# A change to a kernel

A Trainium2 kernel in raw Bass. Each change is traced through the code before it is run; then its result is given, and at the end why.

## The inputs

From the reference program:

~~~python
D_MODEL = 1024
BATCH = 1
SEQ = 512
DEPTH = 4
N_MIXERS = 3
N_A = (DEPTH + 2) // 3
N_B = (DEPTH + 1) // 3
N_C = DEPTH // 3
D_RNN = 1280
A_HEADS = 16
A_HEAD_DIM = D_RNN // A_HEADS
A_CONV = 4
LRU_C = 8.0
D_SGU = D_MODEL
SGU_CHUNK = 128
SGU_GROUPS = 8
SGU_GROUP_DIM = D_SGU // SGU_GROUPS
D_CONV = D_MODEL
C_CONV = 3
D_FF = 4 * D_MODEL
EPS = 1e-6
DEPTH_2 = 1
HEAD_DIM = 64
RWKV_HEADS = 16
RWKV_DIM = RWKV_HEADS * HEAD_DIM
DECAY_LORA = 64
AAA_LORA = 64
GATE_LORA = 160
GN_EPS = HEAD_DIM * 1e-5
RWKV_IN = 3 * RWKV_DIM + DECAY_LORA + AAA_LORA + GATE_LORA
DIL_GROUPS = ((128, 1), (512, 4), (2048, 16))
HEADS_PER_GROUP = 4
ATTN_HEADS = 3 * HEADS_PER_GROUP
ATTN_DIM = ATTN_HEADS * HEAD_DIM
ATTN_OUT_DIM = HEADS_PER_GROUP * HEAD_DIM
IN_SPLITS = (RWKV_DIM, RWKV_DIM, RWKV_DIM, DECAY_LORA, AAA_LORA, GATE_LORA,
             ATTN_DIM, ATTN_DIM, ATTN_DIM, D_MODEL, D_MODEL)
N_IN = RWKV_IN + 3 * ATTN_DIM + 2 * D_MODEL
MEM_LEN = 256
XATTN_HEADS = 4
def setup_inputs(seed=0):
    out = dict(first_inputs(seed))
    for name, value in second_inputs(seed + 1).items():
        if name != "x":
            out[name + "_2"] = value
    return out
def setup_inputs(seed=0):
    import zlib
    import numpy as np
    out = dict(_drawn_inputs(seed))
    spreads = {}
    factors = {'a_gate_a_b': 3.317,
     'norm_mix_g_2': 4.253,
     'a0_2': 4.094,
     'gn_w_2': 8.0,
     'gn_b_2': 8.0,
     'norm_x_g_2': 8.0,
     'norm_mem_g_2': 8.0,
     'norm_ffn_g_2': 11.236,
     'norm_final_g_2': 7.452}
    for name, (base, spread) in spreads.items():
        noise = np.random.default_rng([zlib.crc32(name.encode()), seed]).standard_normal(out[name].shape)
        drawn = base * np.exp(spread * noise) if base else spread * noise
        out[name] = __import__('jax').numpy.asarray(drawn.astype(out[name].dtype))
    for name, factor in factors.items():
        out[name] = (out[name] * factor).astype(out[name].dtype)
    return out
~~~

## The kernel

This version passes the check below. Parts that the changes do not touch are left out, as marked.

~~~python
import math
from contextlib import ExitStack
import concourse.bass as bass
from concourse import mybir
ALU = mybir.AluOpType
ACT = mybir.ActivationFunctionType
AX = mybir.AxisListType
F32 = mybir.dt.float32
F32R = mybir.dt.float32r
P = 128
T = 512
D = 1024
ND = D // P
FF = 4 * D
DRNN = 1280
NR = DRNN // P
HDA = 80
# ... lines 18 to 20 left out
CH = 64
# ... lines 22 to 26 left out
BAND = [(i, o) for o in range(5) for i in range(o * P // HDA * HDA // P, -(-(-(-(o + 1) * P // HDA) * HDA) // P))]
class Stage:
    def __init__(self, name, w, groups, upg, kb, col, row0=0, rhs="x", kind="plain", period=None, swap=False,
                 n=T, only1=False, hook=False):
        self.name, self.w, self.groups, self.upg, self.kb, self.col, self.row0 = name, w, groups, upg, kb, col, row0
        self.rhs, self.kind, self.period, self.swap, self.n, self.only1, self.hook = rhs, kind, period, swap, n, only1, hook
class At:
    def __init__(self, st, i, c, half):
        self.j, self.st, self.c, self.i, self.half_i = i + c, st, c, i, half
    def unit(self, s):
        return self.i * self.st.upg + (self.st.u0 + self.c * self.st.upg + s)
# ... lines 38 to 41 left out
    def group(self):
        return self.i + (self.st.g0 + self.c)
    def pair(self):
        return (self.st.g0 + self.c) % 2
# ... lines 46 to 60 left out
def build(nc, a, out):
# ... lines 62 to 82 left out
    ident = pers("ident", [P, P])
    ones = pers("ones", [P, P])
    headones = pers("headones", [P, P])
    rs = pers("rs", [P, T])
    acc = pers("acc", [P, T])
    tmp = pers("tmp", [P, 2, T + 8])
    hf = pers("hf", [P, 2, T])
    sq = hf
    sd = hf
    prm = [pers(f"prm{i}", [P, P]) for i in range(4)]
    small = pers("small", [P, 64])
# ... lines 94 to 99 left out
    def at(name, kib, shape, dt=F32, base_at=None):
        n = 4
        for s in shape[1:]:
            n *= s
        off = (ARENA if base_at is None else base_at) + int(kib * KIB)
        assert base_at is not None or off + n <= LIMIT, (name, off + n, LIMIT)
        return nc.alloc_sbuf_tensor_at(name, shape, dt, offset=off)
    hh = at("hh", 0, [P, 16, T], F32R)
    hl = at("hl", 32, [P, 16, T], F32R)
    yh = at("yh", 40, [P, NR, T], F32R)
    yl = at("yl", 60, [P, NR, T], F32R)
    xtok = at("xtok", 0, [P, 4, D])
    rows = at("rows", 16, [P, 4, P])
    acc1 = at("acc1", 92, [P, T])
    ga = at("ga", 0, [P, NR, T])
    xc = at("xc", 20, [P, NR, T])
    ra = at("ra", 40, [P, NR, T])
    ig = at("ig", 60, [P, NR, T])
# ... lines 118 to 129 stand in the diff
    qT = at("qT", 0, [P, 6, T])
    kT = at("kT", 12, [P, 6, T])
    vt = at("vt", 24, [P, 4, 768])
    dist = at("dist", 36, [P, 9, P])
    sc = at("sc", 41, [P, 3, 768])
    pt = at("pt", 50, [P, 2, 6, P])
    I32 = mybir.dt.int32
# ... lines 137 to 186 left out
    ps = [ctx.enter_context(nc.psum_tensor(f"ps{i}", [P, T], F32)) for i in range(8)]
# ... lines 188 to 195 left out
    units = sem("units_multiplied")
    evac = sem("tiles_evacuated")
    acted = sem("tiles_acted")
    pooled = sem("pool_done")
    squared = sem("squares_ready")
    split = sem("operands_split")
    ssum = sem("square_sums")
    rooted = sem("roots_ready")
    chain = sem("vector_chain")
    S = {}
    def s(name):
        if name not in S:
            S[name] = sem(name)
        return S[name]
    stages = {}
    order = []
    count = dict(u=0, g=0, a=0, q=0, t=0, n=0)
    def stage(name, *args, **kw):
        st = Stage(name, *args, **kw)
        st.u0, st.g0, st.a0, st.q0, st.t0, st.n0 = (count[k] for k in "ugaqtn")
        st.norm = (count["q"], count["n"] - 1)
        back = {"x": ND, "h": 16, "y": 5 * st.upg if st.upg == 2 else ND, "m": None, "g": None}[st.rhs]
        st.need0 = count["t"] - back if (st.hook or st.rhs in "hy") and back else None
# ... lines 219 to 225 stand in the diff
        count["u"] += st.groups * st.upg
        count["g"] += st.groups
        count["a"] += {"relu": tiles, "fin": tiles, "gelu": tiles, "gelusq": tiles, "sigm": tiles, "spill": tiles, "y": tiles}.get(st.kind, 0) + kw.get("extra_a", 0)
        count["q"] += {"relu": tiles, "fin": tiles + 1, "last": tiles + 1, "gelusq": tiles + 1}.get(st.kind, 0)
        count["t"] += {"relu": tiles, "fin": tiles}.get(st.kind, 0)
        count["n"] += {"fin": 1, "last": 1, "gelusq": 1}.get(st.kind, 0)
        if st.nosplit:
            st.kind = "fin"
        stages[name] = st
        order.append(st)
        return st
    def tiles_split(name, n):
        stages[name] = (count["t"], count["a"])
        count["t"] += n
        count["a"] += n
    lin = lambda c0: (lambda j: j * 256 + c0)
    def norm_from_pool(name):
        stages[name] = (count["q"], count["n"], count["a"], count["t"])
# ... lines 244 to 248 left out
    G_MIX, G_MLP, G_FIN, G_B, G_MIX2, G_X, G_MEM, G_FFN, G_FIN2 = 0, 32, 64, 72, 80, 88, 96, 104, 112
    G_MID, G_SQ = 120, 100
    gain = lambda c: (0, c)
    def mlp(name, w1, w2, g):
        for h in range(2):
            stage(f"{name}_up{h}", w1, 8, 1, 8, lin(h * 2048), kind="relu", hook=h == 0)
            stage(f"{name}_down{h}", w2, 4, 2, 8, lin(0), row0=h * 16, rhs="h", kind="fin" if h else "resid")
            stages[f"{name}_down{h}"].gain = g
    for l in range(4):
        kind, j = l % 3, l // 3
        if kind == 0:
            w = a["a_w_in"][j]
            stage(f"l{l}_branch", w, 5, 1, 8, lin(DRNN), kind="conv4", hook=True)
            stage(f"l{l}_gate", w, 5, 1, 8, lin(0), kind="agate")
# ... lines 263 to 271 stand in the diff
            tiles_split(f"l{l}_mix", ND)
            stage(f"l{l}_out", a["c_w_out"][0], 4, 1, 8, lin(0), rhs="y", kind="fin")
        stages[f"l{l}_out"].gain = G_MLP + 8 * l
        mlp(f"l{l}_mlp", a["mlp_w1"][l], a["mlp_w2"][l], G_MIX + 8 * (l + 1) if l < 3 else None)
        if l == 3:
            stages["l3_mlp_down1"].gain = G_MID
    w2nd = a["w_in_2"][0]
    Q0 = 3 * D + 288
    stage("q", w2nd, 3, 1, 8, lin(Q0), kind="scale", hook=True)
    stage("k", w2nd, 3, 1, 8, lin(Q0 + 768), kind="scale")
    stage("v", w2nd, 3, 1, 8, lin(Q0 + 1536), kind="tok", swap=True)
    stage("memk", a["xa_wkv_2"][0], 4, 1, 8, lin(0), rhs="m", kind="memk", n=MEM)
    stage("memv", a["xa_wkv_2"][0], 4, 1, 8, lin(D), rhs="m", kind="memv", swap=True)
    stage("gates", w2nd, 6, 1, 8, lin(Q0 + 2304), kind="spill").first = 0
# ... lines 286 to 310 left out
    def sp_stage(sp, st):
        def body(p, first):
            for su in range(st.upg):
                w, r, kb, c = weights(st, p.j, su)
# ... lines 315 to 318 left out
                sp.wait_ge(lower, p.unit(su) + 1)
# ... lines 320 to 323 left out
                sp.dma_start(raw[:, p.slot(su), 0:kb], src).then_inc(landed[p.slot(su)], 16)
        run_groups(sp, st, body)
    def act_split(act, p, su):
        act.wait_ge(landed[p.slot(su)], p.turn(su) * 16 + 16)
        act.wait_ge(units, p.unit(su) + 1)
# ... lines 329 to 332 left out
        nc.scalar.activation(wh[:, p.slot(su), 0:n], raw[:, p.slot(su), 0:n], ACT.Copy).then_inc(upper, 1)
    def dve_split(dve, p, su):
        dve.wait_ge(upper, p.unit(su) + 1)
        n = rows_of(p.unit(su))
        nc.vector.tensor_tensor(wl[:, p.slot(su), 0:n], raw[:, p.slot(su), 0:n], wh[:, p.slot(su), 0:n],
                                ALU.subtract).then_inc(lower, 1)
# ... lines 339 to 343 left out
    def pe_stage(pe, st):
        operands = srcs[st.rhs]
        need = (lambda k: st.need0 + k + 1) if st.need0 is not None else None
        def body(p, first):
            banks = [ps[2 * p.pair()], ps[2 * p.pair() + 1]]
            ops = operands
            pe.wait_ge(evac, p.group() * 2 + 2)
            for su in range(st.upg):
                slot = p.slot(su)
                kb = st.kb if st.kind != "merge" else (2, 8)[p.c // 4]
                pe.wait_ge(lower, p.unit(su) + 3)
                k0 = su * kb
                terms = ((wh, 0), (wh, 1), (wl, 0))
                if st.swap:
                    nt = 4 if st.rhs == "x" else 2
                    for tt in range(nt):
                        bank = banks[tt // (nt // 2)]
                        o = bank[:, tt % (nt // 2) * 256:tt % (nt // 2) * 256 + 256]
                        for k in range(kb):
                            if need and tt == 0 and p.c == 0:
                                pe.wait_ge(split, need(k))
# ... lines 365 to 367 left out
                    last.then_inc(units, 1)
                    continue
                mts = (1,) if st.kind == "lora" and p.c == 1 else (0, 1)
                for k in range(kb):
# ... lines 372 to 379 left out
                    if st.kind == "g2":
                        pe.wait_ge(s("side_split"), k + 1)
                        at_ = slice(96 * k, P)
                    if need and (p.c < 1 or st.kind == "merge" and p.c == 4) and not (st.kind == "merge" and p.c < 4):
                        pe.wait_ge(split, need(kk))
# ... lines 385 to 387 left out
                        pe_pairs_within(pe, p.c)
                    if st.name == "gates2" and k == 4:
                        pe_pairs_within(pe, 12 + p.c)
                    for mt in mts:
                        for n_, (wt, oi) in enumerate(terms):
                            last = nc.tensor.matmul(banks[mt][:, 0:st.n], wt[at_, slot, k, mt * P:mt * P + P],
                                                    ops[oi][at_, kk, 0:st.n],
# ... lines 395 to 400 stand in the diff
                    pe.wait_ge(s("mid_summed"), ND)
                    nc.tensor.matmul(ps[5][:], ones[:], acc1[:], start=True, stop=True).then_inc(s("mid_sums"), 1)
            if st.kind == "rkv":
# ... lines 404 to 409 stand in the diff
        pe.wait_ge(pooled, n[0])
        nc.tensor.matmul(ps[4][:], ones[:], acc[:], start=True, stop=True).then_inc(ssum, 1)
    def act_norm(act, n, eps=0):
        act.wait_ge(ssum, n[1] + 1)
        nc.scalar.activation(sd[:, 0], ps[4][:], ACT.Sqrt, scale=1.0 / D, bias=small[:, eps:eps + 1]).then_inc(rooted, 1)
    def dve_norm(dve, n):
        dve.wait_ge(rooted, n[1] + 1)
        link(nc.vector.reciprocal(rs[:], sd[:, 0]))
# ... lines 418 to 422 left out
    def col(k, c):
        return prm[k][:, c:c + 1]
# ... lines 425 to 429 left out
        return prm[0][:, bass.ds(t + st.gain, 1)]
    def act_stage(act, st, dest=None, fn=None, custom=None):
        def body(p, first):
            split_next(act_split, act, p, st)
            if first and st.name == "q":
                act_norm(act, st.norm, 2)
# ... lines 436 to 441 stand in the diff
            for mt in range(2):
                t = p.j * 2 + mt
                if custom or st.kind in ("scale", "resid", "conv4", "tok", "memk", "memv", "g2"):
                    continue
                act.wait_ge(evac, p.group() * 2 + 5 + mt)
                if st.kind in ("fin", "gelusq"):
                    act.wait_ge(pooled, p.i * 2 + (st.q0 + 2 * p.c + mt))
                act.wait_ge(evac, 1)
                if st.kind == "relu":
                    nc.scalar.activation(hh[:, bass.ds(t, 1)], tmp[:, mt:mt + 1, 0:T], ACT.Square).then_inc(acted, 1)
                elif st.kind == "fin":
                    if st.classes:
                        if t >= 2:
                            act.wait_ge(s("mid_summed"), t - 1)
                        nc.scalar.activation(in_classes(xh[:, t]), by4(x[:, t]), ACT.Copy, scale=col(0, G_MID + t)).then_inc(acted, 1)
                        nc.scalar.activation(in_classes(tmp[:, mt, 0:T]), by4(x[:, t]), ACT.Square)
                        nc.scalar.activation(in_classes(sq[:, mt]), by4(x[:, t]), ACT.Square, scale=col(1, G_SQ + t)).then_inc(squared, 1)
                        continue
                    if not st.nosplit:
                        nc.scalar.activation(xh[:, bass.ds(t, 1)], x[:, bass.ds(t, 1)], ACT.Copy,
                                             scale=gaincol(st, t)).then_inc(acted, 1)
                    nc.scalar.activation(sq[:, mt:mt + 1], x[:, bass.ds(t, 1)], ACT.Square).then_inc(squared, 1)
                elif st.kind == "gelusq":
                    nc.scalar.activation(dest[:, bass.ds(t, 1)], tmp[:, mt:mt + 1, 0:T], fn).then_inc(acted, 1)
                    act.wait_ge(acted, p.i * 2 + (st.a0 + 2 * p.c + mt + 3))
                    nc.scalar.activation(sq[:, mt:mt + 1], dest[:, bass.ds(t, 1)], ACT.Square).then_inc(squared, 1)
                elif st.kind in ("gelu", "sigm"):
                    nc.scalar.activation(dest[:, bass.ds(t, 1)], tmp[:, mt:mt + 1, 0:T], fn).then_inc(acted, 1)
        run_groups(act, st, body)
    def pool_stage(pool, st):
        if st.kind not in ("relu", "fin", "gelusq"):
            return
        if st.kind in ("fin", "gelusq"):
            pool_norm_start(pool, st.n0)
        def body(p, first):
            for mt in range(2):
                if st.kind == "relu":
                    pool.wait_ge(evac, p.group() * 2 + 5 + mt)
                    nc.gpsimd.tensor_tensor(hf[:, mt], tmp[:, mt, 0:T], tmp[:, mt, 0:T], ALU.mult).then_inc(pooled, 1)
                else:
                    pool.wait_ge(squared, p.i * 2 + (st.s0 + 2 * p.c + mt + 1))
                    pool.wait_ge(pooled, p.i * 2 + (st.q0 + 2 * p.c + mt + 1))
                    if st.classes:
                        t = p.j * 2 + mt
                        nc.gpsimd.tensor_tensor(acc[:], acc[:], sq[:, mt], ALU.add).then_inc(pooled, 1)
                        if t:
                            pool.wait_ge(s("mid_summed"), t)
                            nc.gpsimd.tensor_tensor(acc1[:], acc1[:], tmp[:, mt, 0:T], ALU.add).then_inc(s("mid_summed"), 1)
                        else:
                            nc.gpsimd.tensor_copy(acc1[:], tmp[:, mt, 0:T]).then_inc(s("mid_summed"), 1)
                        continue
                    nc.gpsimd.tensor_tensor(acc[:], acc[:], sq[:, mt], ALU.add).then_inc(pooled, 1)
        run_groups(pool, st, body)
    def pool_norm_start(pool, n):
        if n:
            pool.wait_ge(ssum, n)
        nc.gpsimd.memset(acc[:], 0.0).then_inc(pooled, 1)
# ... lines 499 to 504 stand in the diff
                    dve.wait_ge(s("mid_root"), 1)
                    nc.vector.reciprocal(acc1[:], acc1[:]).then_inc(s("mid_vector"), 1)
            if early:
                early(p)
            dve.wait_ge(units, p.unit(st.upg - 1) + 3)
            b = 2 * p.pair()
            t0 = p.j * 2
            if custom:
                custom(p, b)
            elif st.kind == "relu":
                for mt in range(2):
                    nc.vector.scalar_tensor_tensor(out=tmp[:, mt, 0:T], in0=ps[b + mt][:], scalar=0.0, in1=rs[:],
                                                   op0=ALU.max, op1=ALU.mult).then_inc(evac, 1)
                for mt in range(2):
                    dve.wait_ge(acted, p.i * 2 + (st.a0 + 2 * p.c + mt + 3))
                    dve.wait_ge(pooled, p.i * 2 + (st.q0 + 2 * p.c + mt + 1))
                    t = t0 + mt
                    nc.vector.tensor_tensor(hl[:, bass.ds(t, 1)], hf[:, mt:mt + 1], hh[:, bass.ds(t, 1)],
                                            ALU.subtract).then_inc(split, 1)
            elif st.kind in ("resid", "fin"):
                for mt in range(2):
                    xt = x[:, bass.ds(t0 + mt, 1)]
                    nc.vector.tensor_tensor(xt, xt, ps[b + mt][:].rearrange("p (a n) -> p a n", a=1),
                                            ALU.add).then_inc(evac, 1)
                if st.kind == "fin" and not st.nosplit:
                    for mt in range(2):
                        t = t0 + mt
                        dve.wait_ge(acted, p.i * 2 + (st.a0 + 2 * p.c + mt + 3))
                        if st.classes:
                            nc.vector.scalar_tensor_tensor(out=in_classes(xl[:, t]), in0=by4(x[:, t]), scalar=col(0, G_MID + t),
                                                           in1=in_classes(xh[:, t]), op0=ALU.mult, op1=ALU.subtract).then_inc(split, 1)
                            continue
                        nc.vector.scalar_tensor_tensor(out=xl[:, bass.ds(t, 1)], in0=x[:, bass.ds(t, 1)],
                                                       scalar=gaincol(st, t), in1=xh[:, bass.ds(t, 1)],
                                                       op0=ALU.mult, op1=ALU.subtract).then_inc(split, 1)
            elif st.kind in ("gelu", "sigm", "gelusq", "spill"):
                for mt in range(2):
                    dve.wait_ge(acted, p.i * 2 + (st.a0 + 2 * p.c + mt + 1))
                    nc.vector.tensor_tensor(tmp[:, mt, 0:T], ps[b + mt][:], rs[:], ALU.mult).then_inc(evac, 1)
            elif st.kind == "scale":
                for mt in range(2):
                    nc.vector.tensor_tensor(dest[:, bass.ds(t0 + mt, 1)],
                                            ps[b + mt][:].rearrange("p (a n) -> p a n", a=1),
                                            rs[:].rearrange("p (a n) -> p a n", a=1), ALU.mult).then_inc(evac, 1)
# ... lines 549 to 576 left out
    def pool_init(pool):
        pool.sem_inc(lower, 2)
        pool.sem_inc(units, 2)
        pool.sem_inc(evac, 4)
# ... lines 581 to 618 left out
    def act_resplit(act, norm, g, first):
        q0, n, a0, _ = norm
# ... lines 621 to 645 left out
    def act_init(act):
# ... lines 647 to 651 left out
        nc.scalar.activation(small[:, 24:44], small[:, 4:24], ACT.Exp, scale=-1.0).then_inc(s("lambda_exp"), 1)
    def dve_softplus(dve):
# ... lines 654 to 672 left out
        nc.vector.tensor_copy(small[:, 4:5], q[:, 0:1]).then_inc(s("lambda_abs"), 1)
# ... lines 674 to 683 left out
    def act_upper(act, name, t, f, src=None, to=None):
        act.wait_ge(s(name + "_y"), src if src is not None else t + 1)
        nc.scalar.activation((yh if to is None else to)[:, t], f, ACT.Copy).then_inc(acted, 1)
    def dve_lower_y(dve, name, t, f):
        dve.wait_ge(acted, stages[name][1] + t + 3)
        nc.vector.tensor_tensor(yl[:, t], f, yh[:, t], ALU.subtract).then_inc(split, 1)
    def done(l):
        return NR * (l // 3)
    def pool_a(pool, l):
        n = f"l{l}"
        for grp in range(2):
            for o in range(5):
                if grp:
                    pool.wait_ge(s("a_band"), done(l) + o + 1)
                mine = [b for b, (_, oo) in enumerate(BAND) if oo == o]
                bs = slice(mine[0], mine[-1] + 1)
                pool.dma_start(gw[:, bs], a["gate_band"][l // 3, grp, :, bs]).then_inc(s(f"gates_landed{o}"), 16)
        for t in range(NR):
            pool.wait_ge(s("a_gates"), 2 * done(l) + 2 * t + 2)
            nc.gpsimd.tensor_tensor(ig[:, t], ig[:, t], xc[:, t], ALU.mult).then_inc(s("a_gated"), 1)
    def dve_conv4(l):
        n, j = f"l{l}", l // 3
        def custom(p, b):
# ... lines 707 to 709 left out
            for mt in range(2):
                t = 2 * p.j + mt
                w = lambda k: col(1, CONVW + (j * 4 + k) * NR + t)
                nc.vector.tensor_tensor(xpad[:, mt, 3:3 + T], ps[b + mt][:], rs[:], ALU.mult).then_inc(evac, 1)
                nc.vector.wait_ge(evac, p.group() * 2 + 5 + mt)
                link(nc.vector.tensor_scalar(xc[:, t], xpad[:, mt, 3:3 + T], w(3), col(1, CONVB + j * NR + t), ALU.mult, ALU.add))
                for k in (2, 1):
                    link(nc.vector.scalar_tensor_tensor(out=xc[:, t], in0=xpad[:, mt, k:k + T], scalar=w(k), in1=xc[:, t],
                                                        op0=ALU.mult, op1=ALU.add))
                nc.vector.scalar_tensor_tensor(out=xc[:, t], in0=xpad[:, mt, 0:T], scalar=w(0), in1=xc[:, t],
                                               op0=ALU.mult, op1=ALU.add).then_inc(s("a_xc"), 1)
                nc.vector.wait_ge(s("a_xc"), done(l) + t + 1)
        return custom
    def pe_a(pe, l):
        n = f"l{l}"
        for t in range(NR):
            grp, o = t // 5, t % 5
            pe.wait_ge(s(f"gates_landed{o}"), 16 * (2 * (l // 3) + grp + 1))
# ... lines 728 to 747 stand in the diff
        for t0 in range(0, NR, 2):
            for t in (t0, t0 + 1):
                act.wait_ge(s("a_band"), done(l) + t + 1)
                b = 4 + 2 * (t % 2)
                nc.scalar.activation(ra[:, t], ps[b][:], ACT.Sigmoid, bias=col(2, GAB + j * NR + t)).then_inc(s("a_gates"), 1)
                nc.scalar.activation(ig[:, t], ps[b + 1][:], ACT.Sigmoid, bias=col(2, GXB + j * NR + t)).then_inc(s("a_gates"), 1)
            if t0 == 0:
                act.wait_ge(s("lambda_abs"), 2)
            for t in (t0, t0 + 1):
                act.wait_ge(s("a_gates"), 2 * done(l) + 2 * t + 2)
                k = j * NR + t
                alink(nc.scalar.activation(th[:, t], ra[:, t], ACT.Tanh, scale=c8[:, 1, k:k + 1]))
                nc.scalar.activation(ra[:, t], ra[:, t], ACT.Exp, scale=c8[:, 0, k:k + 1]).then_inc(s("a_exp"), 1)
        for t in range(NR):
            act.wait_ge(s("a_var"), done(l) + t + 1)
            nc.scalar.activation(th[:, t], th[:, t], ACT.Sqrt).then_inc(s("a_root"), 1)
    def dve_a(dve, l):
        n = f"l{l}"
        for t in range(NR):
            dve.wait_ge(s("a_exp"), done(l) + t + 1)
            link(nc.vector.tensor_tensor(tmp[:, t % 2, 0:T], ra[:, t], ra[:, t], ALU.mult))
            nc.vector.scalar_tensor_tensor(out=th[:, t], in0=tmp[:, t % 2, 0:T], scalar=1.0, in1=th[:, t],
                                           op0=ALU.add, op1=ALU.mult).then_inc(s("a_var"), 1)
        for t in range(NR):
            dve.wait_ge(s("a_root"), done(l) + t + 1)
            dve.wait_ge(s("a_gated"), done(l) + t + 1)
            nc.vector.tensor_tensor(ig[:, t], th[:, t], ig[:, t], ALU.mult).then_inc(s("a_u"), 1)
    def act_gate(l):
        n = f"l{l}"
        def custom(p):
            for mt in range(2):
                t = 2 * p.j + mt
                nc.scalar.wait_ge(evac, p.group() * 2 + 5 + mt)
                nc.scalar.activation(ga[:, t], tmp[:, mt, 0:T], ACT.Gelu_apprx_tanh).then_inc(s("a_gelu"), 1)
# ... lines 782 to 788 left out
    def dve_gate(l):
        n = f"l{l}"
        def outputs(ts):
            for t in ts:
                nc.vector.wait_ge(s("a_gelu"), done(l) + t + 1)
                nc.vector.wait_ge(s("a_h"), done(l) + t + 1)
                nc.vector.tensor_tensor(ga[:, t], xc[:, t], ga[:, t], ALU.mult).then_inc(s("a_y"), 1)
# ... lines 796 to 798 left out
        def custom(p, b):
            j = p.j
            for mt in range(2):
                if j:
                    nc.vector.wait_ge(s("a_gelu"), done(l) + 2 * j - 1 + mt)
                nc.vector.tensor_tensor(tmp[:, mt, 0:T], ps[b + mt][:], rs[:], ALU.mult).then_inc(evac, 1)
            if j:
                outputs((2 * j - 2, 2 * j - 1))
            for t in (2 * j, 2 * j + 1):
                nc.vector.wait_ge(s("a_u"), done(l) + t + 1)
                nc.vector.tensor_tensor_scan(xc[:, t], ra[:, t], ig[:, t], 0.0, ALU.mult, ALU.add).then_inc(s("a_h"), 1)
            if j:
                lowers((2 * j - 2, 2 * j - 1))
            if j == 4:
                outputs((8, 9))
                lowers((8, 9))
# ... lines 815 to 876 stand in the diff
            for mt in range(2):
                link(nc.vector.memset(pc[:, mt, 0:2], 0.0))
        for mt in range(2):
            t = t0 + mt
            w = lambda k: col(2, CCONV + k * 8 + t)
            if which == 0:
                nc.vector.tensor_tensor(gcs[:, mt], ps[b + mt][:], rs[:], ALU.mult).then_inc(evac, 1)
            elif which == 1:
                nc.vector.tensor_tensor(tmp[:, mt, 0:T], ps[b + mt][:], rs[:], ALU.mult).then_inc(evac, 1)
                nc.vector.wait_ge(evac, p.group() * 2 + 5 + mt)
                link(nc.vector.tensor_tensor(pc[:, mt, 2:2 + T], tmp[:, mt, 0:T], gcs[:, mt], ALU.mult))
# ... lines 888 to 891 left out
            else:
                nc.vector.tensor_tensor(tmp[:, mt, 0:T], ps[b + mt][:], rs[:], ALU.mult).then_inc(evac, 1)
                nc.vector.wait_ge(evac, p.group() * 2 + 5 + mt)
                nc.vector.tensor_tensor(cv[:, mt], cv[:, mt], tmp[:, mt, 0:T], ALU.mult).then_inc(s("l2_y"), 1)
# ... lines 896 to 909 left out
        for n_, delta in enumerate(range(3, -4, -1)):
# ... lines 911 to 926 left out
    def dve_tok(p, b):
        for tt in range(4):
            ins = nc.vector.tensor_scalar(vt[:, tt, p.j * 256:p.j * 256 + 256], ps[b + tt // 2][:, tt % 2 * 256:tt % 2 * 256 + 256],
                                          rscol[:, tt:tt + 1], None, ALU.mult)
            if tt % 2:
                ins.then_inc(evac, 1)
        dve_attn_scores(nc.vector, after_group(G["v"], p.c))
    def pe_rscol(pe):
        pe.wait_ge(evac, stages["q"].g0 * 2 + 6)
        pe.wait_ge(s("mid_root"), 1)
        for tt in range(4):
# ... lines 938 to 1019 left out
    def act_attn_slot(act, k):
        if 0 <= k < NCOMBO:
            r = k % 3
            act.wait_ge(s("at_max"), k + 1)
            act.activation(sc[:, r], sc[:, r], ACT.Exp, scale=0.125,
                           bias=stat[:, 3 + r:4 + r], accum_out=den[:, r:r + 1]).then_inc(s("at_exp"), 1)
# ... lines 1026 to 1034 left out
    def dve_before(st):
        def early(p):
# ... lines 1037 to 1049 left out
        for mt in range(2):
# ... lines 1051 to 1062 left out
        for mt in range(2):
# ... lines 1064 to 1082 left out
        for mt in range(2):
# ... lines 1084 to 1110 left out
        for mt, m, d in zip(mts, mu, dests):
# ... lines 1112 to 1114 left out
        for mt in mts:
            nc.vector.tensor_tensor(by4(tmp[:, mt, 1:T + 1]), in_classes(ps[b + mt][:]), in_classes(rs[:]), ALU.mult).then_inc(evac, 1)
    def shift_end(n0, mts, mu, dests, done):
        for e, (mt, m, d) in enumerate(zip(mts, mu, dests)):
# ... lines 1119 to 1155 left out
        which, jj = c % 3, c // 3
# ... lines 1157 to 1214 left out
        act.activation(t5, t2, ACT.Exp, scale=-LOG_DECAY).then_inc(s("pair_exp"), 1)
        act.wait_ge(s("pair_exp"), 2 * q + 1)
        act.activation(t2, t2, ACT.Exp, scale=LOG_DECAY).then_inc(s("pair_exp"), 1)
# ... lines 1218 to 1307 left out
        which, jj = p.j % 3, p.j // 3
# ... lines 1309 to 1313 left out
        for mt in range(2):
# ... lines 1315 to 1321 left out
        for mt in range(2):
# ... lines 1323 to 1325 left out
    X, Z, Yt, W0, U, ST = (ck[n_] for n_ in ("X", "Z", "Yt", "W0", "U", "ST"))
# ... lines 1327 to 1480 left out
    def b3(bank, n_=CH):
# ... lines 1482 to 1515 left out
    def dve_chunks(dve):
# ... lines 1517 to 1520 left out
        pair = mk[:, 0:2].unsqueeze(1).to_broadcast([P, 4, 2, CH])
# ... lines 1522 to 1598 left out
        for mt in range(2):
# ... lines 1600 to 1614 left out
    def act_merge(p):
        ts = {2: (0, 1), 3: range(2, ND)}.get(p.j, ())
# ... lines 1617 to 1644 left out
        for n_, t in enumerate(MEM_TILES):
# ... lines 1646 to 1656 left out
        for n_, t in enumerate(MEM_TILES):
# ... lines 1658 to 1662 left out
        n_ = p.j + (4 if p.st.name == "memv" else 0)
        if n_ >= 2:
            nc.vector.wait_ge(s(f"kv_stored{n_ % 2}"), 16 * (n_ // 2))
        for mt in range(2):
# ... lines 1667 to 1669 left out
        for n_ in range(8):
# ... lines 1671 to 1707 left out
    def act_cross(act):
        for n in range(17):
            if n < 16:
                act.wait_ge(s("cx_max"), n + 1)
                act.activation(sx[:, n % 4], ps[4 + n % 2][:, 0:MEM], ACT.Exp, scale=1.0 / 16, bias=stx[:, 4 + n % 4:5 + n % 4],
                               accum_out=stx[:, 8 + n % 4:9 + n % 4]).then_inc(s("cx_exp"), 1)
# ... lines 1714 to 1810 left out
    def dve_second(dve):
        nc.vector.memset(small[:, 45:46], 0.0).then_inc(s("mid_vector"), 1)
# ... lines 1813 to 1854 left out
    def act_final(act):
        act_norm(act, final_norm)
        for n_ in range(8):
            act.wait_ge(s("late_turned"), 16 + n_ + 1)
            nc.scalar.activation(xtok[:, n_ // 2, n_ % 2 * T:n_ % 2 * T + T], ps[4 + n_ % 4][:], ACT.Copy).then_inc(s("late_copied"), 1)
# ... lines 1860 to 1866 left out
    G = stages
    def pool_mlp(pool, n):
        for h in range(2):
            pool_stage(pool, G[f"{n}_up{h}"])
            pool_stage(pool, G[f"{n}_down{h}"])
    @block.sync
    def _(sp):
        sp_init(sp)
        for st in order:
            sp_stage(sp, st)
            if st.name == "l1_v":
                sp_b(sp)
            sp_extra(sp, st.name)
        sp_final(sp)
    @block.gpsimd
    def _(pool):
        pool_init(pool)
        for l in range(4):
# ... lines 1885 to 1891 stand in the diff
        pool_second(pool)
    @block.tensor
    def _(pe):
        pe_init(pe)
        for l in range(4):
            if l % 3 == 0:
                pe_stage(pe, G[f"l{l}_branch"])
                pe_a(pe, l)
                pe_stage(pe, G[f"l{l}_gate"])
# ... lines 1901 to 1907 stand in the diff
            for h in range(2):
                pe_stage(pe, G[f"l{l}_mlp_up{h}"])
                pe_stage(pe, G[f"l{l}_mlp_down{h}"])
        pe_second(pe)
        pe_final(pe)
    @block.scalar
    def _(act):
        act_split(act, At(order[0], 0, 0, 0), 0)
        act_init(act)
        for l in range(4):
            if l % 3 == 0:
                act_stage(act, G[f"l{l}_branch"])
# ... lines 1920 to 1928 stand in the diff
            for h in range(2):
                act_stage(act, G[f"l{l}_mlp_up{h}"])
                act_stage(act, G[f"l{l}_mlp_down{h}"])
        act_second(act)
        act_final(act)
    @block.vector
    def _(dve):
        dve_split(dve, At(order[0], 0, 0, 0), 0)
        dve_init(dve)
        dve_softplus(dve)
        for l in range(4):
            if l % 3 == 0:
                dve_stage(dve, G[f"l{l}_branch"], custom=dve_conv4(l))
# ... lines 1942 to 1950 stand in the diff
            for h in range(2):
                dve_stage(dve, G[f"l{l}_mlp_up{h}"])
                dve_stage(dve, G[f"l{l}_mlp_down{h}"])
        dve_second(dve)
        dve_final(dve)
    ctx.close()
_INS = [
    "x", "norm_mix_g", "norm_mlp_g", "final_norm_g", "a_w_in", "a_conv_w", "a_conv_b", "gate_band", "a_gate_a_b",
    "a_gate_x_b", "a_lambda", "a_w_out", "b_w_in", "b_norm_g", "b_w_s", "b_s_bias", "b_w_out",
# ... lines 1960 to 1964 left out
def pack_gates(inputs):
# ... lines 1966 to 1968 left out
    full = np.zeros((2, layers, 2, n, n), w.dtype)
# ... lines 1970 to 1990 left out
~~~

## The check

Each version is built for the chip and then run in the instruction-level simulator with its race detector on. The run must end, and the outputs must be finite and agree with the reference within bounds. A version can fail by a data race, a semaphore race, a deadlock, NaN or inf, wrong values, a read of memory that it has not written, or a refusal by the build. The simulator fills memory that was never written with NaN and refuses most reads of bytes that still belong to an earlier tile.

## Change 1, to the kernel above

~~~diff
--- before.py
+++ after.py
@@ -118,12 +118,13 @@
     gw = at("gw", 80, [P, len(BAND), 2, P])
     th = ga
     xpad = at("xpad", 72, [P, 2, T + 8])
-    vv = at("vv", 0, [P, ND, T])
+    mixed_v = at("mixed_v", 0, [P, ND, T])
     uu = at("uu", 16, [P, ND, T])
     wsT = at("wsT", 32, [P, 8, P])
     wsr = at("wsr", 36, [P, 8, P])
-    vtok = at("vtok", 80, [P, 2, 4, P])
-    sbrow = at("sbrow", 84, [1, 8 * P])
+    vtok = at("vtok", 76, [P, 4, D])
+    sbias = at("sbias", 56, [P, 8, P])
+    brs, bsq, bsum, brv = small[:, 4:8], small[:, 8:24], small[:, 24:28], small[:, 28:32]
     gcs = at("gcs", 0, [P, 2, T])
     pc = at("pc", 4, [P, 2, T + 8])
     cv = at("cv", 9, [P, 2, T])
@@ -219,7 +220,7 @@
         st.s0 = 8 * count["n"]
         st.nosplit = name == "ffn_down1"
         st.classes = name == "l3_mlp_down1"
-        st.loop = st.kind in ("relu", "resid", "fin", "gelu", "sigm", "scale", "gelusq") and not st.classes and st.kb != 5
+        st.loop = st.kind in ("relu", "resid", "fin", "scale") and not st.classes and st.kb != 5
         tiles = 2 * st.groups
         if st.nosplit:
             st.kind = "last"
@@ -263,9 +264,10 @@
             tiles_split(f"l{l}_mix", NR)
             stage(f"l{l}_out", a["a_w_out"][j], 4, 2, 5, lin(0), rhs="y", kind="fin")
         elif kind == 1:
-            stage(f"l{l}_v", a["b_w_in"][0], 4, 1, 8, lin(D), kind="gelusq", hook=True)
+            stage(f"l{l}_v", a["b_w_in"][0], 4, 1, 8, lin(D), kind="vtok", swap=True, hook=True)
             stage(f"l{l}_u", a["b_w_in"][0], 4, 1, 8, lin(0), kind="gelu")
-            tiles_split(f"l{l}_mix", ND)
+            stages[f"l{l}_mix"] = (count["t"], count["a"])
+            count["t"] += ND
             stage(f"l{l}_out", a["b_w_out"][0], 4, 1, 8, lin(0), rhs="y", kind="fin")
         else:
             stage(f"l{l}_in", a["c_w_in"][0], 12, 1, 8, lambda j: [1, 2, 0][j % 3] * D + j // 3 * 256, kind="conv3", hook=True)
@@ -395,6 +397,8 @@
                                                     start=k == 0 and su == 0 and n_ == 0,
                                                     stop=k == kb - 1 and su == st.upg - 1 and n_ == 2)
                 last.then_inc(units, 1)
+            if first and st.kind == "vtok":
+                pe_b_columns(pe, st.norm)
             if first:
                 pe_norm(pe, st.norm)
                 if st.name == "q":
@@ -404,6 +408,8 @@
                 pe_pairs(pe, p.c)
             if st.name == "gates2":
                 pe_pairs(pe, 12 + p.c)
+            if st.name == "l1_u":
+                pe_b(pe, p.c)
             pe_attn_slot(pe, after_group(st, p.c))
         run_groups(pe, st, body)
     def pe_norm(pe, n):
@@ -436,6 +442,8 @@
                 act.wait_ge(s("mid_sums"), 1)
                 nc.scalar.activation(acc1[:], ps[5][:], ACT.Sqrt, scale=1.0 / D, bias=small[:, 0:1]).then_inc(s("mid_root"), 1)
             elif first:
+                if st.kind == "vtok":
+                    act_b_columns(act)
                 act_norm(act, st.norm)
             if custom:
                 custom(p)
@@ -499,6 +507,8 @@
     def dve_stage(dve, st, dest=None, custom=None, early=None):
         def body(p, first):
             split_next(dve_split, dve, p, st)
+            if first and st.kind == "vtok":
+                dve_b_columns(dve)
             if first:
                 dve_norm(dve, st.norm)
                 if st.name == "q":
@@ -728,20 +738,11 @@
             pe.wait_ge(s("a_xc"), done(l) + 5 * grp + 5)
             if t >= 2:
                 pe.wait_ge(s("a_gates"), 2 * done(l) + 2 * (t - 1))
-            full, low, high = ([(b, i) for b, (i, oo) in enumerate(BAND) if oo == o and i - o == e] for e in (0, 1, -1))
-            LO, HI, ALL = slice(0, 64), slice(64, P), slice(0, P)
-            first = [(rows_, b, i, g) for g in range(2) for rows_, part in ((LO, low), (HI, high))[g:g + 1] for b, i in part]
-            last_ = [(rows_, b, i, g) for g in range(2) for rows_, part in ((HI, high), (LO, low))[g:g + 1] for b, i in part]
-            middle = [(ALL, b, i, g) for g in range(2) for b, i in full]
-            seq = first + middle + last_
-            for m, (rows_, b, i, g) in enumerate(seq):
-                mine = [n_ for n_, e in enumerate(seq) if e[3] == g]
-                if m == len(first) + len(middle):
-                    pe.wait_ge(s("a_halves"), done(l) + t + 1)
-                last = nc.tensor.matmul(ps[4 + 2 * (t % 2) + g][:], gw[rows_, b, g], xc[rows_, 5 * grp + i],
-                                        start=m == mine[0], stop=m == mine[-1])
-                if m == len(first) - 1:
-                    last.then_inc(s("a_halves"), 1)
+            mine = [(b, i) for b, (i, oo) in enumerate(BAND) if oo == o]
+            for g in range(2):
+                for m, (b, i) in enumerate(mine):
+                    last = nc.tensor.matmul(ps[4 + 2 * (t % 2) + g][:], gw[:, b, g], xc[:, 5 * grp + i],
+                                            start=m == 0, stop=m == len(mine) - 1)
             last.then_inc(s("a_band"), 1)
     def act_a(act, l):
         n, j = f"l{l}", l // 3
@@ -815,62 +816,108 @@
         return custom
     def sp_b(sp):
         sp.dma_start(wsr[:], a["b_w_s"][0].rearrange("g t s -> t g s")).then_inc(s("ws_landed"), 16)
-        sp.dma_start(sbrow[:], a["b_s_bias"][0].rearrange("(a g) t -> a (g t)", a=1)).then_inc(s("sb_landed"), 16)
+        sp.dma_start(sbias[:], a["b_s_bias"][0].rearrange("g t -> (g t)").partition_broadcast(P)
+                     .rearrange("p (g t) -> p g t", g=8)).then_inc(s("sb_landed"), 16)
     def pool_b(pool):
         pool.wait_ge(s("ws_landed"), 16)
         nc.gpsimd.affine_select(out=wsr[:], in_=wsr[:], compare_op=ALU.is_ge, fill=0.0, base=0,
                                 pattern=[[0, 8], [-1, P]], channel_multiplier=1).then_inc(s("ws_masked"), 1)
-    def pe_b(pe, norm):
-        pe.wait_ge(s("ws_masked"), 1)
-        for g in range(8):
-            last = nc.tensor.transpose(ps[5 + g // 4][:, g % 4 * P:g % 4 * P + P], wsr[:, g], ident[:])
-        last.then_inc(s("ws_turned"), 1)
-        pe_norm(pe, norm)
-        pe.wait_ge(s("sb_landed"), 16)
-        pe.wait_ge(s("wsT_ready"), 2)
-        for g in range(8):
-            pe.wait_ge(s("v_normed"), g + 1)
-            if g >= 2:
-                pe.wait_ge(s("vtok_ready"), g - 1)
-            for c in range(4):
-                last = nc.tensor.transpose(ps[4 + g % 2][:, c * P:c * P + P], vv[:, g, c * P:c * P + P], ident[:])
-            last.then_inc(s("v_turned"), 1)
-            pe.wait_ge(s("vtok_ready"), g + 1)
-            if g >= 2:
-                pe.wait_ge(s("l1_y"), g - 1)
-            for c in range(4):
-                o = ps[6 + g % 2][:, c * P:c * P + P]
-                nc.tensor.matmul(o, ones[0:1, :], sbrow[0:1, g * P:g * P + P], start=True, stop=False)
-                last = nc.tensor.matmul(o, vtok[:, g % 2, c], wsT[:, g], start=False, stop=True)
-            last.then_inc(s("mixed"), 1)
-    def act_b(act, norm):
-        act_norm(act, norm)
-        for g in range(8):
-            act.wait_ge(s("v_turned"), g + 1)
-            if g >= 2:
-                act.wait_ge(s("mixed"), g - 1)
-            nc.scalar.activation(vtok[:, g % 2], ps[4 + g % 2][:].rearrange("p (c n) -> p c n", c=4), ACT.Copy)\
-                .then_inc(s("vtok_ready"), 1)
-            if g:
-                act_upper(act, "l1", g - 1, uu[:, g - 1])
-        act_upper(act, "l1", 7, uu[:, 7])
-    def dve_b(dve, norm):
-        dve.wait_ge(s("ws_turned"), 1)
-        for h in range(2):
-            nc.vector.tensor_copy(wsT[:, 4 * h:4 * h + 4], ps[5 + h][:].rearrange("p (c n) -> p c n", c=4))\
-                .then_inc(s("wsT_ready"), 1)
-        dve_norm(dve, norm)
-        dve.wait_ge(acted, stages["l1_u"].a0 + 10)
-        for g in range(8):
-            nc.vector.scalar_tensor_tensor(out=vv[:, g], in0=vv[:, g], scalar=col(0, G_B + g), in1=rs[:],
-                                           op0=ALU.mult, op1=ALU.mult).then_inc(s("v_normed"), 1)
-        for g in range(9):
-            if g < 8:
-                dve.wait_ge(s("mixed"), g + 1)
-                nc.vector.tensor_tensor(uu[:, g], uu[:, g], ps[6 + g % 2][:], ALU.mult).then_inc(s("l1_y"), 1)
-            if g:
-                dve.wait_ge(s("l1_y"), g)
-                dve_lower_y(dve, "l1_mix", g - 1, uu[:, g - 1])
+    def pe_b_columns(pe, norm):
+        pe.wait_ge(pooled, norm[0])
+        for tt in range(4):
+            last = nc.tensor.matmul(ps[5][:, tt:tt + 1], acc[:, tt * P:tt * P + P], ones[:, 0:1], start=True, stop=True)
+        last.then_inc(s("b_turned"), 1)
+    def act_b_columns(act):
+        act.wait_ge(s("b_turned"), 1)
+        act.activation(brs, ps[5][:, 0:4], ACT.Sqrt, scale=1.0 / D, bias=small[:, 0:1]).then_inc(s("b_roots"), 1)
+    def dve_b_columns(dve):
+        dve.wait_ge(s("b_roots"), 1)
+        nc.vector.reciprocal(brs, brs).then_inc(s("b_columns"), 1)
+    def act_v(p):
+        act, j = nc.scalar, p.c
+        act.wait_ge(units, p.unit(0) + 3)
+        act.wait_ge(s("b_columns"), 1)
+        b = 2 * p.pair()
+        for tt in range(4):
+            act.activation(vtok[:, tt, j * 256:j * 256 + 256], ps[b + tt // 2][:, tt % 2 * 256:tt % 2 * 256 + 256],
+                           ACT.Gelu_apprx_tanh, scale=brs[:, tt:tt + 1]).then_inc(s("v_tokens"), 1)
+        for tt in range(4):
+            act.wait_ge(s("v_tokens"), 8 * j + 4 + tt)
+            act.activation(mixed_v[:, tt, j % 2 * 256:j % 2 * 256 + 256], vtok[:, tt, j * 256:j * 256 + 256], ACT.Square,
+                           accum_out=bsq[:, 4 * tt + j:4 * tt + j + 1]).then_inc(s("v_tokens"), 1)
+    def dve_v(p, b):
+        nc.vector.wait_ge(s("v_tokens"), 8 * p.c + 4)
+        for mt in range(2):
+            nc.vector.memset(small[:, 48 + 2 * p.c + mt:49 + 2 * p.c + mt], 0.0).then_inc(evac, 1)
+    def dve_v_norm(dve):
+        dve.wait_ge(s("v_tokens"), 32)
+        nc.vector.tensor_reduce(bsum, bsq.rearrange("p (t j) -> p t j", j=4), AX.X, ALU.add).then_inc(s("b_columns"), 1)
+        dve.wait_ge(s("b_roots"), 2)
+        nc.vector.reciprocal(brv, bsum).then_inc(s("b_columns"), 1)
+    def act_v_norm(act):
+        act.wait_ge(s("b_columns"), 2)
+        act.activation(bsum, bsum, ACT.Sqrt, scale=1.0 / D, bias=small[:, 0:1]).then_inc(s("b_roots"), 1)
+        act.wait_ge(s("b_columns"), 3)
+        for tt in range(4):
+            act.activation(vtok[:, tt], vtok[:, tt], ACT.Copy, scale=brv[:, tt:tt + 1]).then_inc(s("v_tokens"), 1)
+    def pe_b(pe, c):
+        if c == 0:
+            pe.wait_ge(s("ws_masked"), 1)
+            for g in range(8):
+                last = nc.tensor.transpose(ps[5 + g // 4][:, g % 4 * P:g % 4 * P + P], wsr[:, g], ident[:])
+            last.then_inc(s("b_turned"), 1)
+        if c in (1, 2):
+            pe.wait_ge(s("v_tokens"), 36)
+            pe.wait_ge(s("wsT_ready"), 2)
+            for g in range(4 * c - 4, 4 * c):
+                if c == 2:
+                    pe.wait_ge(s("mixed_out"), g - 3)
+                for tt in range(4):
+                    last = nc.tensor.matmul(ps[4 + g % 4][:, tt * P:tt * P + P], vtok[:, tt, g * P:g * P + P], wsT[:, g],
+                                            start=True, stop=True)
+                last.then_inc(s("mixed"), 1)
+    def act_u(p):
+        act = nc.scalar
+        for mt in range(2):
+            act.wait_ge(evac, p.group() * 2 + 5 + mt)
+            act.activation(uu[:, 2 * p.c + mt], tmp[:, mt, 0:T], ACT.Gelu_apprx_tanh).then_inc(acted, 1)
+        for t in {2: range(4), 3: range(4, ND)}.get(p.c, ()):
+            act.wait_ge(s("l1_y"), t + 1)
+            act.activation(yh[:, t], uu[:, t], ACT.Copy).then_inc(s("l1_upper"), 1)
+    def dve_mixed(dve, gs):
+        dve.wait_ge(s("sb_landed"), 16)
+        for g in gs:
+            dve.wait_ge(s("mixed"), g + 1)
+            nc.vector.scalar_tensor_tensor(out=mixed_v[:, g].rearrange("p (c n) -> p c n", c=4),
+                                           in0=ps[4 + g % 4][:].rearrange("p (c n) -> p c n", c=4), scalar=col(0, G_B + g),
+                                           in1=sbias[:, g].unsqueeze(1).to_broadcast([P, 4, P]),
+                                           op0=ALU.mult, op1=ALU.add).then_inc(s("mixed_out"), 1)
+    def dve_product(dve, ts):
+        for t in ts:
+            dve.wait_ge(acted, stages["l1_u"].a0 + t + 3)
+            dve.wait_ge(s("mixed_out"), t + 1)
+            nc.vector.tensor_tensor(uu[:, t], uu[:, t], mixed_v[:, t], ALU.mult).then_inc(s("l1_y"), 1)
+    def dve_lower_l1(dve, ts):
+        for t in ts:
+            dve.wait_ge(s("l1_upper"), t + 1)
+            nc.vector.tensor_tensor(yl[:, t], uu[:, t], yh[:, t], ALU.subtract).then_inc(split, 1)
+    def dve_u(p):
+        dve = nc.vector
+        if p.c == 1:
+            dve.wait_ge(s("b_turned"), 2)
+            for h in range(2):
+                dve.tensor_copy(wsT[:, 4 * h:4 * h + 4], ps[5 + h][:].rearrange("p (c n) -> p c n", c=4))\
+                    .then_inc(s("wsT_ready"), 1)
+        elif p.c == 2:
+            dve_mixed(dve, range(4))
+            dve_product(dve, range(4))
+        elif p.c == 3:
+            dve_mixed(dve, range(4, 8))
+            dve_lower_l1(dve, range(4))
+            dve_product(dve, (4, 5))
+    def dve_b(dve):
+        dve_product(dve, (6, 7))
+        dve_lower_l1(dve, range(4, ND))
     def dve_conv3(p, b):
         which, t0 = p.j % 3, p.j // 3 * 2
         if p.j == 0:
@@ -1885,7 +1932,6 @@
             if l % 3 == 0:
                 pool_a(pool, l)
             if l == 1:
-                pool_stage(pool, G["l1_v"])
                 pool_b(pool)
             pool_stage(pool, G[f"l{l}_out"])
             pool_mlp(pool, f"l{l}_mlp")
@@ -1901,7 +1947,6 @@
             elif l == 1:
                 pe_stage(pe, G["l1_v"])
                 pe_stage(pe, G["l1_u"])
-                pe_b(pe, G["l1_u"].norm)
             else:
                 pe_stage(pe, G["l2_in"])
             pe_stage(pe, G[f"l{l}_out"])
@@ -1920,9 +1965,9 @@
                 act_a(act, l)
                 act_stage(act, G[f"l{l}_gate"], custom=act_gate(l))
             elif l == 1:
-                act_stage(act, G["l1_v"], vv, ACT.Gelu_apprx_tanh)
-                act_stage(act, G["l1_u"], uu, ACT.Gelu_apprx_tanh)
-                act_b(act, G["l1_u"].norm)
+                act_stage(act, G["l1_v"], custom=act_v)
+                act_v_norm(act)
+                act_stage(act, G["l1_u"], custom=act_u)
             else:
                 act_stage(act, G["l2_in"], custom=act_conv3)
             act_stage(act, G[f"l{l}_out"])
@@ -1942,9 +1987,10 @@
                 dve_a(dve, l)
                 dve_stage(dve, G[f"l{l}_gate"], custom=dve_gate(l))
             elif l == 1:
-                dve_stage(dve, G["l1_v"])
-                dve_stage(dve, G["l1_u"])
-                dve_b(dve, G["l1_u"].norm)
+                dve_stage(dve, G["l1_v"], custom=dve_v)
+                dve_v_norm(dve)
+                dve_stage(dve, G["l1_u"], early=dve_u)
+                dve_b(dve)
             else:
                 dve_stage(dve, G["l2_in"], custom=dve_conv3)
             dve_stage(dve, G[f"l{l}_out"])
~~~

### Trace

1. Hunks in order.
- Buffers: `mixed_v` 0..16 KiB, `vtok` 76..92, `sbias` 56..60, and small columns 4..31 as `brs`, `bsq`, `bsum`, `brv`.
- `st.loop` loses gelu, sigm and gelusq.
- `l1_v` becomes kind vtok with swap. `l1_mix` adds 8 to t only.
- PE, Act and DVE stages gain `*_b_columns` hooks, and PE calls `pe_b(pe, p.c)` in `l1_u`.
- `pe_a` uses full 128-row blocks and drops `a_halves`.
- The l1 functions are rewritten over banks 4..7 with b_turned, b_roots, b_columns, v_tokens, mixed, mixed_out, l1_y and l1_upper. The l1 call sites change, and Pool loses its `l1_v` stage.

2. Does the arena collide? `yh` uses 8 tiles in l1, 40..56, and `yl` uses 60..76. `sbias` and `vtok` take only tiles 8 and 9 of each, plus 80..92; `acc1` begins at 92. `wsT` is 32..36, `wsr` 36..40, `uu` 16..32. All are disjoint within l1.

3. Can the new writes hit operands still read by the l0 down matmuls? `hh` spans 0..32 and `hl` 32..64. Act's first write of `vtok` and `mixed_v` follows `act.wait_ge(units, p.unit(0) + 3)`. With a base of 2 that means the first `l1_v` unit is complete, so every earlier matmul is too, since the Trainium skill says MATMULs complete in program order. The `sbias` DMA comes after SP's last `l1_v` load, which waited `lower` at unit+1, so `l1_v` unit 1 was split. Its `act_split` had waited `units` at unit+1, which is the last l0 down unit. `hl` is free at 56..60.

4. Are the counters still in step? `l1_v` adds nothing to a, q, t or n, and Act, Pool and PE no longer increment acted, squared, pooled or a second ssum for it. `l1_u` adds 8 to a, and `act_u` increments `acted` 8 times. The mix adds 8 to t, and `dve_lower_l1` increments `split` 4+4 times. The yh copies use `l1_upper`, matching the missing a addition. `l1_out` therefore starts at the right a0, q0, n0 and need0. Pool's memset of `acc` waits `ssum` at n0, after `pe_norm`, which PE issues behind the column matmuls.

5. First group of `l1_v`. PE multiplies into pair banks, then `pe_b_columns` waits `pooled` and writes ps[5] columns 0..3: acc slices transposed against a column of ones give one sum of squares per token. b_turned=1. Act takes the root into `brs`, b_roots=1. DVE inverts it, b_columns=1. Act then runs `act_norm`, and `act_v` waits b_columns 1. No engine waits on a later item of its own queue. The deciding code of `run_groups` is left out, but rs, or in `l1_v` `brs`, is needed by group 0 of every hooked stage, so `first` must be group 0 there.

6. v_tokens by hand. Group j starts at 8j; four gelus reach 8j+4. Squares wait 8j+4+tt and reach 8j+8. j=0: waits 4,5,6,7. j=2: 20..23. j=3: 28..31, ending at 32. `dve_v` waits 8j+4, when all PSUM reads are finished, then adds two to `evac` through memsets, so PE's bank reuse is ordered. Scratch in `mixed_v` is reused every second j behind those waits. `bsq` index 4tt+j fits the "(t j)" reduction.

7. Norm of v. DVE waits 32, reduces, b_columns=2; Act roots `bsum`, b_roots=2; DVE writes `brv`, b_columns=3; Act scales four token rows, v_tokens=36. In-place reads are all behind a wait. The Trainium skill warns that DRAIN does not make same-engine read-after-write safe; here `bsum` crosses to Act and back, so a semaphore covers it.

8. Do the small columns clobber live values? They held lambda scratch. The definition of `c8` is left out. Yet softplus ends by copying `q[:, 0:1]` into `small[:, 4:5]`, which would spoil a `c8` stored there, so the printed line points to separate storage. In `l1_v`, columns 48..55 are only written by dummies; later owners are unseen.

9. `l1_u`, c=0: PE turns `wsr` into ps[5] and ps[6], b_turned=2. Act's old read of ps[5] precedes evac values PE already awaited. c=1: DVE's early call copies to `wsT`, wsT_ready=2; PE waits v_tokens 36 and wsT_ready 2, writes g=0..3 in ps[4..7], mixed=4. c=2: DVE mixes and multiplies tiles 0..3 (acted at a0+3..a0+6, tiles finished in c=1). PE's g=4 waits mixed_out 1, g=7 waits 4, so each bank is read before overwriting. Act copies yh 0..3 after l1_y 1..4.

10. c=3 and the tail: DVE mixes g=4..7, lowers 0..3 on l1_upper 1..4, multiplies tiles 4 and 5, then evacuates group 3. Act gelus tiles 6 and 7, then waits l1_y 5..8. `dve_b` needs acted for tiles 6 and 7, which come before those waits, and supplies l1_y 7 and 8. Is there a cycle? Act's gelus need evac, which DVE gives before `dve_b`; none forms. Splits of the next weights stand first in each body.

11. Values. lhsT `vtok[:, tt, g*P:]` is [s, channel] and `wsT[:, g]` is [s, t], giving [channel, t] at column tt*128, the layout of `uu`. The per-channel gain commutes with token mixing, and the bias is added after it without gain, as before. The `sbias` row [g,t] repeats over four chunks. Each PSUM column block has start and stop in one matmul, so clearing written bits of its bank loses no partial sum.

12. `pe_a`: block counts are 2,3,3,3,2, 13 in all, loaded full height. Rows formerly skipped should be zero, since `full` comes from `np.zeros`; the packing lines are left out. Accumulation per bank runs sequentially, and `a_band` is raised on the last matmul of both banks. The removed `a_halves` wait and increment were a pair inside the same loop.

13. Operand legality: Act and DVE read PSUM, Pool does not; DVE's mix has one PSUM tensor input; `vtok` writes are fp32; Act's Gelu and Copy take [P,1] scales. Unrolling the gelu stages only makes indices plain integers.

14. Weighing: no fault followed from a step. The riskiest access is Act's write of `vtok` and `mixed_v` over old MLP and gate storage, closed by `act.wait_ge(units, p.unit(0) + 3)`. Remaining doubt lies in unseen uses of `small` and of the arena. The forecast is that this version should pass.

Verdict before the run: it passes the check (chance of passing: 83 in 100).

### Result

The version passed the check. It also gave the right result on a Trainium2 chip.

## Why change 1 passed

A near version failed with a data race:

~~~text
RaceCondition: Single-core race (core 0)
WRITE(hf_61) without proper synchronization with prior op READ(hf_61) which is DVE instruction #338, but this WRITE is only synchronized with DVE instructions through #337.
Prior Instruction I-22914 : DVE Reciprocal wait:S[roots_ready]>=3 out=[dt.float32@rs_58_set:[[512, 128], [1, 512]]] in=[dt.float32@hf_61_set:[[1024, 128], [1, 512]]]  update:S[vector_chain]++1
Current Instruction I-18670 : ACT Activation wait:S[v_tokens]>=4 out=[dt.float32@hf_61_set:[[1024, 128], [1, 256]], dt.float32@small_66_set+8:[[64, 128], [1, 1]]] in=[dt.float32@vtok_88_set:[[4096, 128], [1, 256]], 0, 1, 0] func=ActivationFunctionType.Square  update:S[v_tokens]++1
~~~

From that version to this one:

~~~diff
--- before.py
+++ after.py
@@ -844,10 +844,10 @@
         for tt in range(4):
             act.wait_ge(s("v_tokens"), 8 * j + 4 + tt)
-            act.activation(sq[:, tt // 2, tt % 2 * 256:tt % 2 * 256 + 256], vtok[:, tt, j * 256:j * 256 + 256], ACT.Square,
+            act.activation(mixed_v[:, tt, j % 2 * 256:j % 2 * 256 + 256], vtok[:, tt, j * 256:j * 256 + 256], ACT.Square,
                            accum_out=bsq[:, 4 * tt + j:4 * tt + j + 1]).then_inc(s("v_tokens"), 1)
     def dve_v(p, b):
         nc.vector.wait_ge(s("v_tokens"), 8 * p.c + 4)
         for mt in range(2):
-            nc.vector.memset(small[:, 44 + mt:45 + mt], 0.0).then_inc(evac, 1)
+            nc.vector.memset(small[:, 48 + 2 * p.c + mt:49 + 2 * p.c + mt], 0.0).then_inc(evac, 1)
     def dve_v_norm(dve):
         dve.wait_ge(s("v_tokens"), 32)
~~~

The tightest place is the first group of `l1_v`. `sq`, `sd` and `hf` are one buffer: `act_norm` writes the root to `sd[:, 0]`, and DVE reads it in `link(nc.vector.reciprocal(rs[:], sd[:, 0]))`. DVE issues `dve_b_columns` before `dve_norm`, so Act's `act.wait_ge(s("b_columns"), 1)` covers only the earlier reciprocal of `brs`. Nothing then orders Act's squares after the read of the root.

The near version put those squares in `sq[:, tt // 2, ...]`. Its message names the pair: I-22914, the Reciprocal that reads `hf_61`, and I-18670, the first Square (`v_tokens`>=4), ordered only through DVE #337, likely the `brs` reciprocal. The rule comes from the message: a write needs an ordering with the earlier read itself.

This version writes `mixed_v[:, tt, j % 2 * 256:...]`, which DVE's norm never touches. The former `hh` bytes there are free because `act.wait_ge(units, p.unit(0) + 3)` follows the MLP's matmuls. Halves reused at j=2 are behind `v_tokens` 20 and up. DVE's later writes to `mixed_v` follow `mixed`, which PE raises after `v_tokens` 36.

The dummy memsets also moved from columns 44 and 45 to 48..55; the old columns' own effect was not run.

The trace in hindsight. Steps 3 and 6 carried the forecast: they closed the scratch in `mixed_v` by the `units` and `v_tokens` waits, and their numbers recount correctly. The trace never compared that scratch with the norm root in `hf`, the place where the near version broke. Step 8's "softplus ends by copying" is not shown: lines after that copy are left out, so the claim about `c8` was a guess. Step 5's reading of `first` and step 12's zero rows rested on left-out lines too. The block counts 2,3,3,3,2 are right. The passing result settles the doubts on `small`, the arena and the zero rows for this check's inputs.

To carry over. When a change adds a scratch write on one engine beside a norm, list the buffer's aliases and check that the awaited semaphore covers the other engine's last read, since an increment from an earlier instruction on that engine does not.
